# A change to a kernel

A Trainium2 kernel in raw Bass. Each change is traced through the code before it is run; then its result is given, and at the end why.

## The inputs

From the reference program:

~~~python
D_MODEL = 1024
BATCH = 1
SEQ = 512
DEPTH = 2
GLA_HEADS = 4
GLA_DK = 64
GLA_DV = 128
GLA_LOWRANK = 16
GLA_TAU = 16.0
GLA_CHUNK = 64
DIFF_HEADS = 4
DIFF_DQK = 64
DIFF_DV = 128
Q_BLOCK = 128
NUM_BUCKETS = 32
MAX_DISTANCE = 128
S5_GROUPS = 32
S5_GROUP_CH = 16
S5_STATE = 64
S5_WIDTH = S5_GROUPS * S5_GROUP_CH
S5_DT_MIN = 1e-3
S5_DT_MAX = 1e-1
D_FF = 2816
N_BRANCH = 3
ADA_CHUNKS = 9
EPS = 1e-6
GLA_QK_W = GLA_HEADS * GLA_DK
GLA_V_W = GLA_HEADS * GLA_DV
DIFF_QK_W = DIFF_HEADS * 2 * DIFF_DQK
DIFF_V_W = DIFF_HEADS * DIFF_DV
BRANCH_W = 512
SPLIT_WIDTHS = (GLA_QK_W, GLA_QK_W, GLA_V_W, GLA_V_W, GLA_LOWRANK,
                DIFF_QK_W, DIFF_QK_W, DIFF_V_W, S5_WIDTH, N_BRANCH * D_MODEL)
IN_W = 256 + 256 + 512 + 512 + 16 + 512 + 512 + 512 + 512 + 3 * 1024
kernel_name = 'hybrid_gla_diffattn_s5_macaron_block'
~~~

The reference program's inputs, by name, type and shape:

~~~text
x: float32 [1, 512, 1024]
c: float32 [1, 1024]
rel_bias: float32 [32, 8]
w_ada: float32 [2, 1024, 9216]
b_ada: float32 [2, 9216]
norm_pre: float32 [2, 3, 1024]
norm_post: float32 [2, 3, 1024]
ffn1_w_up: float32 [2, 1024, 5632]
ffn1_w_down: float32 [2, 2816, 1024]
ffn2_w_up: float32 [2, 1024, 5632]
ffn2_w_down: float32 [2, 2816, 1024]
w_in: float32 [2, 1024, 6672]
gla_w_alpha: float32 [2, 16, 256]
gla_b_alpha: float32 [2, 256]
gla_norm: float32 [2, 512]
diff_lambda: float32 [2, 4, 64]
diff_norm: float32 [2, 512]
s5_lam_re: float32 [2, 32, 64]
s5_lam_im: float32 [2, 32, 64]
s5_log_step: float32 [2, 32]
s5_b_re: float32 [2, 32, 64, 16]
s5_b_im: float32 [2, 32, 64, 16]
s5_c_re: float32 [2, 32, 16, 64]
s5_c_im: float32 [2, 32, 16, 64]
s5_d: float32 [2, 32, 16]
s5_w_glu: float32 [2, 512, 1024]
s5_b_glu: float32 [2, 1024]
w_branch: float32 [2, 3, 512, 1024]
w_out: float32 [2, 1024, 1024]
~~~

## The kernel

This version passes the check below. Parts that the changes do not touch are left out, as marked.

~~~python
import math
from contextlib import ExitStack
import numpy as np
import concourse.bass as bass
from concourse import mybir
F32 = mybir.dt.float32
F32R = mybir.dt.float32r
BF16 = mybir.dt.bfloat16
I32 = mybir.dt.int32
ALU = mybir.AluOpType
ACT = mybir.ActivationFunctionType
AX_X = mybir.AxisListType.X
P = 128
D_MODEL, SEQ, DEPTH, D_FF = 1024, 512, 2, 2816
KT = D_MODEL // P
FT = D_FF // P
TB = SEQ // P
# ... lines 18 to 46 left out
CHUNKS = 2 * FFN_CHUNKS + len(MIXER)
# ... lines 48 to 56 left out
def mixer_tiles():
    tiles, evac = {}, {"act": 0, "vec": 0, "sub": 0}
    t, ready = 0, FFN_TILES
    order = []
    for i, (name, n, engine) in enumerate(MIXER):
# ... lines 62 to 75 left out
TILES, EMPTIED, READY_BEFORE_FFN2 = mixer_tiles()
# ... lines 77 to 92 left out
DOWN_ORDER = (4, 5, 6, 7, 0, 1, 2, 3)
WIDE_ORDER = tuple(range(KT))
BOUNDARIES = 3 * DEPTH
SQ_SLOTS = 6
# ... lines 97 to 101 left out
        self.sem = ctx.enter_context(nc.semaphore(name))
        self.per_layer, self.head_start = per_layer, head_start
    def of(self, layer, k):
        return layer * self.per_layer + k + self.head_start
class Steps:
    def __init__(self, engine, counter):
        self.engine, self.counter, self.n = engine, counter, 0
# ... lines 109 to 114 left out
def build(nc, x, c, rel_bias, w_ada, b_ada, norm_pre, norm_post, ffn1_w_up, ffn1_w_down, ffn2_w_up, ffn2_w_down,
# ... lines 116 to 118 left out
    with ctx:
# ... lines 120 to 128 left out
        y_sub = at("y_sub", 16, [P, KT, SEQ])
# ... lines 130 to 134 left out
        ones = at("ones", 96.5, [P, P])
# ... lines 136 to 140 left out
        sum_w = at("sum_w", 103, [P, 3, KT, 2])
# ... lines 142 to 154 left out
        post_gain = at("post_gain", 104.375, [P, 24])
# ... lines 156 to 170 left out
        sq_buf = shared("sq_buf", 90, [P, SQ_SLOTS, SEQ])
        cross = at("cross", 32, [P, KT, SEQ])
# ... lines 173 to 246 left out
        mg_hi = shared("mg_hi", 8, [P, KT, SEQ], F32R)
        mg_lo = shared("mg_lo", 74, [P, KT, SEQ], F32R)
        bank = [ctx.enter_context(nc.psum_tensor(f"bank{i}", [P, SEQ], F32)) for i in range(8)]
        bias_dram = nc.dram_tensor("bias_line_dram", (N_MAPS, LINE), F32, kind="Internal").ap()
        bias_copies = nc.dram_tensor("bias_copies_dram", (N_MAPS, BIAS_COPIES, LINE), F32, kind="Internal").ap()
        sums, h_rstd_bank = bank[4], bank[6]
        def y_rstd_bank(q):
            return bank[1 if q == BOUNDARIES - 1 else 5]
        def signal(name, per_layer, head_start=0):
            return Signal(ctx, nc, name, per_layer, head_start)
        def sem(name):
            return ctx.enter_context(nc.semaphore(name))
# ... lines 259 to 265 left out
        silu_done = signal("silu_done", 2 * FT, 2)
        prod_done = signal("prod_done", 2 * FT, 2)
        g_hi_ready = signal("g_hi_ready", 2 * FT)
        g_lo_ready = signal("g_lo_ready", 2 * FT, 2)
# ... lines 270 to 275 stand in the diff
        roots_ready, inverses_ready = sem("roots_ready"), sem("inverses_ready")
        y_rstd_ready, h_rstd_ready = sem("y_rstd_ready"), sem("h_rstd_ready")
        modulated = signal("modulated", KT)
# ... lines 279 to 326 left out
        YG, YS, YGA, YD, MG = 0, 4, 8, 12, 16
# ... lines 328 to 368 left out
        def tile_done(engine, L, t):
            if t.last:
                done = chunk_done[(L * CHUNKS + t.chunk) % 2]
                engine.wait_ge(done.sem, slot_value(done, L * CHUNKS + t.chunk))
            else:
# ... lines 374 to 379 stand in the diff
            return chunk_of(L, f"su{j // 8}") % 2 * 8 + j % 8
        def ada_slots(L, f):
            return range(1) if f == 1 and L == DEPTH - 1 else range(3)
# ... lines 383 to 388 left out
        def _(sp):
            def load(L, s, n, dst, src):
                sp.wait_ge(hi_split[s].sem, hi_split[s].of(L, n - 1))
                sp.wait_ge(lo_split[s].sem, lo_split[s].of(L, n - 1))
                sp.dma_start(dst, src).then_inc(raw_loaded[s].sem, 16)
            def load_ffn(L, f, c0, w_up, w_down):
                def up(j):
                    for half in range(2):
                        s = (c0 + half) % 2
                        n = (c0 + half) // 2 + j + 1
                        src = w_up[L, :, bass.ds(j * 256 + half * D_FF, 256)].rearrange("(k p) n -> p k n", p=P)
                        load(L, s, n, raw[s][:, :].rearrange("p (k n) -> p k n", k=KT), src)
                def ada_round(j):
                    for s in ada_slots(L, f):
# ... lines 403 to 407 left out
                        elif s == 0:
# ... lines 409 to 423 left out
                for j in range(0, FT // 4):
                    for half in range(2):
                        s = (c1 + 1 + half) % 2
                        n = (c1 + 1 + half) // 2 + j + 1
                        src = w_down[L, bass.ds(j * 512 + half * 256 + 256, 256), :].rearrange("(k p) n -> p k n", p=P)
                        load(L, s, n, raw[s][:, :].rearrange("p (k n) -> p k n", k=2), src)
            def load_chunk(L, name):
# ... lines 431 to 441 left out
                elif name[:2] == "wo":
                    load(L, s, ch // 2 + 1, raw[s][:, :].rearrange("p (k n) -> p k n", k=KT),
                         w_out[L, :, 256 * i:256 * i + 256].rearrange("(k p) n -> p k n", p=P))
                else:
                    src = s5_w_glu[L] if name[:3] == "glu" else w_branch[L, {"bg": 0, "bd": 1, "bs": 2}[name[:2]]]
                    load(L, s, ch // 2 + 1, raw[s][:, :].rearrange("p (k n) -> p k n", k=4),
                         src[:, 512 * i:512 * i + 512].rearrange("(k p) n -> p k n", p=P))
# ... lines 449 to 461 left out
            for l in range(DEPTH):
                def row(dst, src):
                    sp.dma_start(dst, src).then_inc(rows_loaded, 16)
# ... lines 465 to 486 left out
            for L in range(DEPTH):
# ... lines 488 to 490 left out
                last = chunk_done[(L * CHUNKS + C_MIX - 1) % 2]
                sp.wait_ge(last.sem, slot_value(last, L * CHUNKS + C_MIX - 1))
# ... lines 493 to 522 left out
        def _(pe):
# ... lines 524 to 526 left out
            def matmul3(dst, hi, lo, rhi, rlo, first, last):
                pe.matmul(dst, hi, rhi, start=first, stop=False)
                pe.matmul(dst, hi, rlo, start=False, stop=False)
                return pe.matmul(dst, lo, rhi, start=False, stop=last)
            def begin_sums(n):
                pe.matmul(sums[:, 0:n], ident[:, :], no_w[:, 0:n], start=True, stop=False)
            def y_square_sums(q, ui, i, m):
                pe.wait_ge(sq_ready.sem, sq_ready.of(q, i + 1))
# ... lines 535 to 541 stand in the diff
                for b in range(TB):
                    x = pe.matmul(sums[:, 8 + b:9 + b], cross[:, m, b * P:(b + 1) * P], cross_w[:, 0:1], start=False, stop=last and b == TB - 1)
                return x
            def cross_total(q, m):
                pe.wait_ge(cross_summed.sem, cross_summed.of(q, KT - 2))
                cross_sums(q, m, False)
            def cross_last(q, m):
                pe.wait_ge(cross_ready.sem, cross_ready.of(q, KT))
# ... lines 550 to 557 left out
                    i = pe.transpose(dst, rstd_pair[:, col + b:col + b + 1].to_broadcast([P, P]), ident[:, :])
                i.then_inc(h_rstd_ready if col else y_rstd_ready, 1)
            def fill(ch, n):
# ... lines 561 to 571 stand in the diff
                    cross_last(q, order[KT - 1])
                    pe.wait_ge(lo_split[ch % 2].sem, slot_value(lo_split[ch % 2], ch))
                    fill(ch, 3)
                pe.wait_ge(inverses_ready, 2 * q + 2)
                rstd_rows(0, q)
                if q < BOUNDARIES - 1:
# ... lines 578 to 581 left out
            def ffn(L, f, c0):
                ui = 2 * f
# ... lines 584 to 599 left out
                def first_up():
                    q = 3 * L + ui
# ... lines 602 to 629 left out
                def ada_columns(j):
                    for s in ada_slots(L, f):
                        pe.wait_ge(ada_step.sem, ada_step.of(L, (ada_index(L, f, j, s) + 1) * KT))
                        for t in range(2):
# ... lines 634 to 637 left out
                            m = pe.matmul(bank[7][:, bass.ds(column, 1)], ada_acc[s][:, t * P:(t + 1) * P],
                                          ones[:, 0:1], start=True, stop=True)
# ... lines 640 to 651 left out
                def down(s, n, kt, first, last):
# ... lines 653 to 655 left out
                    pe.wait_ge(g_lo_ready.sem, g_lo_ready.of(L, i0 + kt + 2))
                    order = [(k, m) for m in DOWN_ORDER for k in range(2)] if last else \
                        [(k, m) for k in range(2) for m in ((4, 5, 6, 7, 0, 1, 2, 3) if first else range(KT))]
                    for k, m in order:
# ... lines 660 to 662 left out
                        if isinstance(kt, int):
                            rh, rl = g_hi[:, kt + k, :], g_lo[:, kt + k, :]
                        else:
                            rh, rl = flat(g_hi[:, cols(kt + k), :]), flat(g_lo[:, cols(kt + k), :])
                        i = matmul3(bank[m][:, :], wh[:, k, m * P:(m + 1) * P], wl[:, k, m * P:(m + 1) * P], rh, rl,
                                    first and k == 0, last and k == 1)
                        if last and k == 1:
# ... lines 670 to 676 stand in the diff
                        norms(L, ui, DOWN_ORDER)
                down(c1 % 2, c1 // 2 + 1, 0, True, False)
                with pe.Fori(0, FT // 4 - 1) as j:
# ... lines 680 to 684 left out
            def bank_free(L, t):
                last = t.before
                if last is not None and last.engine == "sub":
# ... lines 688 to 694 stand in the diff
                hi, lo, n, ready = src or (u_hi, u_lo, KT, None)
                begin, end = part or (0, n)
                if begin == 0:
                    if k == 0:
                        pe.wait_ge(lo_split[s].sem, slot_value(lo_split[s], ch))
                    bank_free(L, t)
                w = 512 if n == 4 else chunk_widths(name)
                hi_slot, lo_slot = (gq_hi, gq_lo) if name == "gq" else (w_hi[s], w_lo[s])
                wh = hi_slot[:, 0:n * w].rearrange("p (k n) -> p k n", k=n)
                wl = lo_slot[:, 0:n * w].rearrange("p (k n) -> p k n", k=n)
                for kt in range(begin, end):
                    if k == 0 and ready is not None:
# ... lines 707 to 712 stand in the diff
                q = 3 * L + 1
                first, second = (chunk_of(L, f"su{i}") % 2 for i in range(2))
                for i in range(2):
# ... lines 716 to 728 left out
                for kt in range(1, KT - 1):
                    pe.wait_ge(u_ready.sem, u_ready.of(q, kt + 1))
                    for t in range(S5_T):
                        dst = bank[t][:, :].rearrange("p (s n) -> p s n", s=2)
                        pe.matmul(dst, u_hi[:, kt, t::S5_T], wh[:, :, kt, :], start=False, stop=False)
                        pe.matmul(dst, u_hi[:, kt, t::S5_T], wl[:, :, kt, :], start=False, stop=False)
                        pe.matmul(dst, u_lo[:, kt, t::S5_T], wh[:, :, kt, :], start=False, stop=False)
# ... lines 736 to 743 left out
            def value_tile(L, name, k, begin=0, end=2 * KT):
                ch = chunk_of(L, name)
                s = ch % 2
                t = TILES[name, k]
# ... lines 748 to 753 left out
                for step in range(begin, end):
                    half, kt = divmod(step, KT)
# ... lines 756 to 758 left out
                    pe.matmul(dst, u_hi[:, kt, tok], wh[:, kt, :], start=kt == 0, stop=False)
                    pe.matmul(dst, u_lo[:, kt, tok], wh[:, kt, :], start=False, stop=False)
                    m = pe.matmul(dst, u_hi[:, kt, tok], wl[:, kt, :], start=False, stop=kt == KT - 1)
                if end == 2 * KT:
                    m.then_inc(chunk_done[s].sem if t.last else tile_ready.sem, 1)
# ... lines 764 to 770 left out
            def turn_u(L, q):
                bk = bank[4 + q % 2]
                if q == 0:
                    t = TILES["su1", 1]
# ... lines 775 to 777 left out
                for i in range(4):
                    m = pe.transpose(bk[:, i * P:(i + 1) * P], su_tok[:, su_at(L, 4 * q + i)].rearrange("p t n -> p (t n)"), ident[:, :])
                m.then_inc(u_turned.sem, 1)
            def turn_in_w(L, q):
# ... lines 782 to 789 left out
                for part in range(2):
                    for i in range(4):
                        m = pe.transpose(bank[4 + 2 * (q % 2) + part][:, i * P:(i + 1) * P],
                                         s5_in_w[:, part, 4 * q + i].rearrange("p t g h -> p (t g h)"), ident[:, :])
                    m.then_inc(wt_turned.sem, 1)
            def kernels(L):
# ... lines 796 to 798 left out
                for q in range(4):
                    for part in range(2):
                        for i in range(4):
                            j = 4 * q + i
                            m = pe.matmul(bank[6][32 * i:32 * i + 32, q * P:(q + 1) * P],
                                          s5_in_w[:, part, j, 0].rearrange("p g h -> p (g h)"),
                                          s5_ct[:, part, j, 0:S5_T].rearrange("p t g n -> p (t g n)"), start=part == 0, stop=part == 1)
                m.then_inc(k_ready.sem, 1)
            def s5_in(L, q):
# ... lines 808 to 811 left out
                for part in range(2):
                    for i in range(4):
                        m = pe.matmul(bank[4 + part][:, i * P:(i + 1) * P], s5_wt[:, q, part, i * P:(i + 1) * P],
                                      s5_u[:, q, i * P:(i + 1) * P], start=True, stop=True)
                m.then_inc(bu_ready.sem, 1)
            def s5_out(L, q):
# ... lines 818 to 822 left out
                for i in range(4):
# ... lines 824 to 826 left out
                    for part in range(2):
                        m = pe.matmul(dst, s5_x[:, part, i, :], s5_ct[:, part, j, 1:].rearrange("p t g n -> p (t g n)"),
                                      start=False, stop=part == 1)
# ... lines 830 to 839 left out
            def gla_alpha(L):
                pe.wait_ge(alpha_loaded.sem, alpha_loaded.of(L, 16))
                pe.wait_ge(emptied["act"].sem, emptied["act"].of(L, TILES["ga", 0].emptied))
# ... lines 843 to 877 left out
            def head_ms(L, hh, bk):
                pe.wait_ge(o_squared.sem, o_squared.of(L, hh + 1))
                pe.wait_ge(o_copied.sem, o_copied.of(L, hh + 1))
                for b in range(TB):
                    m = pe.matmul(bank[bk][:, b:b + 1], o_sq[:, b * P:(b + 1) * P], inv_d[:, 1:2], start=True, stop=True)
                m.then_inc(o_ms.sem, 1)
            def gla_out(L, hd, b):
                t, par = divmod(hd, 2)
                rows = slice(64 * par, 64 * par + 64)
                bk = 6 + hd % 2
# ... lines 888 to 892 left out
                pe.matmul(bank[bk][:, b * P:(b + 1) * P], gv[:, b, hd * P:(hd + 1) * P], att[:, hd % 2, b, :],
                          start=True, stop=False)
                for n in (2 * b, 2 * b + 1):
                    if n:
                        tok = slice(n * GLA_CHUNK, (n + 1) * GLA_CHUNK)
                        m = pe.matmul(bank[bk][:, tok], s_state[rows, t, n, :], gq[rows, t, tok], start=False, stop=n % 2 == 1)
                if b == TB - 1:
                    m.then_inc(o_ready.sem, 1)
            def head_rstd(L, hh, bk):
# ... lines 902 to 904 left out
                spread(bank[bk], 4 * (hh % 4)).then_inc(o_rstd.sem, 1)
# ... lines 906 to 931 left out
            def mixer(L):
# ... lines 933 to 938 left out
                for n, (name, k) in enumerate(SIDE):
                    (value_tile if name[:2] == "gv" else chunk_tile)(L, name, k)
# ... lines 941 to 945 left out
                for name in ("glu1", "glu0"):
                    for k in range(4):
                        chunk_tile(L, name, k, (yg_hi, yg_lo, 4, YG))
                for name in ("bs0", "bs1"):
                    for k in range(4):
                        chunk_tile(L, name, k, (ys_hi, ys_lo, 4, YS))
                gla_alpha(L)
                for k in range(2):
                    chunk_tile(L, "dq0", k)
                for k in range(2):
                    chunk_tile(L, "dq1", k)
                gla_turn_keys(L)
                for k in range(2):
                    chunk_tile(L, "dk0", k)
                gla_states(L, 0)
                chunk_tile(L, "dk1", 0)
                gla_scores(L, 0)
                chunk_tile(L, "dk1", 1)
# ... lines 964 to 977 left out
                for b in range(TB):
                    gla_out(L, 3, b)
                    chunk_tile(L, "gg0", 0, None, part=(2 * b, 2 * b + 2))
                    if b == 1:
                        head_ms(L, 2, 6)
                chunk_tile(L, "gg0", 1, None, part=(0, 3))
                head_ms(L, 3, 7)
                chunk_tile(L, "gg0", 1, None, part=(3, KT))
                for hd in range(2):
                    head_rstd(L, hd, 4 + hd)
                chunk_tile(L, "gg1", 0, None, part=(0, 4))
                for hd in range(2, 4):
                    head_rstd(L, hd, 2 + hd)
                chunk_tile(L, "gg1", 0, None, part=(4, KT))
                diff_scores(L, 0, 0)
                chunk_tile(L, "gg1", 1)
                for i in range(DIFF_HEADS * TB):
# ... lines 995 to 997 left out
                    for name, k in BESIDE_DIFF[i]:
                        chunk_tile(L, name, k, (yga_hi, yga_lo, 4, YGA) if name[0] == "b" else None)
# ... lines 1000 to 1004 left out
                chunk_tile(L, "gd2", 0)
                diff_out(L, DIFF_HEADS - 1)
                chunk_tile(L, "gd2", 1)
                head_ms(L, 4 + DIFF_HEADS - 1, 7)
                chunk_tile(L, "gd3", 0)
                for hd in range(DIFF_HEADS):
                    head_rstd(L, 4 + hd, 4 + hd % 2)
                chunk_tile(L, "gd3", 1)
                for name in ("bd0", "bd1"):
# ... lines 1014 to 1022 stand in the diff
            pe.transpose(bank[7][:, 0:KT], c_row[:, :], ident[0:KT, 0:KT]).then_inc(c_turned, 1)
            pe.wait_ge(x_loaded, 16)
            for m in range(6):
# ... lines 1026 to 1051 left out
            def summed_columns(i):
                n = FIRST_BY_VEC[i]
                pe.wait_ge(first_ada_step, (i + 1) * KT)
                for t in range(2):
                    m = pe.matmul(bank[7][:, 2 * n + t:2 * n + t + 1], first_ada_acc[i][:, t * P:(t + 1) * P], ones[:, 0:1],
# ... lines 1057 to 1070 left out
            pe.matmul(bank[7][:, 2 * n:2 * n + 1], first_ada_acc[4][:, 0:P], ones[:, 0:1], start=True, stop=True).then_inc(first_column, 1)
# ... lines 1072 to 1087 left out
        def _(act):
# ... lines 1089 to 1115 left out
            def modulate(q):
                ui = q % 3
                for m in range(KT):
                    act.wait_ge(modulated.sem, modulated.of(q, m + 1))
                    act.activation(u_hi[:, m, :], mod_buf[:, m % 2, :], ACT.Identity,
                                   bias=ada[:, 24 * ui + m:24 * ui + m + 1]).then_inc(u_hi_ready.sem, 1)
                    if ui == 1 and m == 4:
                        split_gq(q // 3)
                    if ui != 1 and q and m == 4:
# ... lines 1125 to 1134 stand in the diff
                act.wait_ge(raw_loaded[s].sem, 16 * (ch // 2 + 1))
                act.activation(gq_hi[:, :], raw[s][:, :], ACT.Copy).then_inc(hi_split[s].sem, 1)
            def norms(q, second):
                if q < BOUNDARIES - 1:
# ... lines 1139 to 1142 left out
                else:
                    act.wait_ge(sq_summed.sem, sq_summed.of(q, KT))
                act.activation(roots[:, 0:TB], sums[:, 0:2 * TB].rearrange("p (b t) -> p b t", t=2)[:, :, 0], ACT.Sqrt, bias=EPS_COL)\
                   .then_inc(roots_ready, 1)
                if q < BOUNDARIES - 1:
# ... lines 1148 to 1150 left out
            def sines():
                act.wait_ge(theta_ready, 1)
                act.activation(pscr[:, 8], pscr[:, 3], ACT.Sin).then_inc(sines_ready, 1)
                act.activation(pscr[:, 9], pscr[:, 3], ACT.Sin, scale=0.5).then_inc(sines_ready, 1)
# ... lines 1155 to 1157 left out
            def ffn(L, f, c0):
# ... lines 1159 to 1194 left out
                last = c1 + FT // 2 - 1
                q = 3 * L + 2 * f
                if q < BOUNDARIES - 1:
                    split(L, (last + 1) % 2, (last + 1) // 2 + 1)
                for i, m in enumerate(DOWN_ORDER):
                    if i < KT - 1:
                        act.wait_ge(tile_ready.sem, tile_ready.of(L, f * READY_BEFORE_FFN2 + FT + i + 1))
                    else:
                        act.wait_ge(chunk_done[last % 2].sem, slot_value(chunk_done[last % 2], last))
                    y_tile(q, i, m, m)
                    if q % 3 == 2 and q < BOUNDARIES - 1:
                        if i == 1:
                            split_first_half(q, last + 2, c1 + 5)
                        if i == 3:
                            split_second_half(q, last + 2)
                norms(q, last + 2)
            def tile_wait(L, name, k):
                t = TILES[name, k]
                tile_done(act, L, t)
                return bank[t.bank]
            def empty(L, name, k):
# ... lines 1216 to 1220 left out
                elif kind in ("gq", "gk"):
                    ins = act.activation((gq if kind == "gq" else gk)[:, k, :], b[:, :], ACT.Copy)
                elif kind == "ga":
                    act.wait_ge(y_turned.sem, y_turned.of(L, 4))
                    ins = act.activation(a_low[:, :], b[0:LOWRANK, :], ACT.Copy)
                elif kind in ("gv", "dv"):
# ... lines 1227 to 1231 left out
                elif kind == "gr":
                    act.wait_ge(ct_ready.sem, ct_ready.of(L, 1))
                    ins = act.activation(gr[:, 2 * i + k, :], b[:, :], ACT.Silu)
                elif kind == "gs":
# ... lines 1236 to 1238 left out
                    elif m < 6:
# ... lines 1240 to 1243 left out
                elif kind == "gl":
                    ins = act.activation(z_gate[:, k, :], b[:, :], ACT.Sigmoid, bias=vec(L, V_BGLU + 4 + k, V_BGLU + 5 + k))
                elif kind == "dq":
                    ins = act.activation(dq[:, 2 * i + k, :], b[:, :], ACT.Copy, scale=0.125)
                elif kind == "dk":
# ... lines 1249 to 1256 left out
            def keep_c(L):
                act.wait_ge(c_turned_s5.sem, c_turned_s5.of(L, 1))
                for part in range(2):
                    for d in range(2):
                        rows = slice(64 * d, 64 * d + 64)
                        src = bank[6 + part][rows, :].rearrange("p (j g n) -> p j g n", g=2, n=S5_CH)[:, :, d, :]
                        act.activation(s5_c[rows, part], src, ACT.Copy, scale=-1.0 if part else 1.0).then_inc(c_kept.sem, 1)
            def place_b(L):
                act.wait_ge(b_ready.sem, b_ready.of(L, 1))
                act.wait_ge(s5_zeroed.sem, s5_zeroed.of(L, 1))
                for part in range(2):
                    for g in range(2):
                        rows = slice(64 * g, 64 * g + 64)
                        act.activation(s5_in_w[rows, part, :, 0, g, :], s5_b[rows, part], ACT.Copy).then_inc(b_placed.sem, 1)
            def place_c(L):
                act.wait_ge(c_kept.sem, c_kept.of(L, 4))
                act.wait_ge(s5_zeroed.sem, s5_zeroed.of(L, 2))
                for part in range(2):
                    for g in range(2):
                        rows = slice(64 * g, 64 * g + 64)
                        act.activation(s5_ct[rows, part, :, 0, g, :], s5_c[rows, part], ACT.Copy).then_inc(c_placed.sem, 1)
# ... lines 1278 to 1280 left out
            def keep_wt(L, q):
                for part in range(2):
                    act.wait_ge(wt_turned.sem, wt_turned.of(L, 2 * q + part + 1))
                    act.activation(s5_wt[:, q, part, :], bank[4 + 2 * (q % 2) + part][:, :], ACT.Copy).then_inc(wt_kept.sem, 1)
# ... lines 1285 to 1296 left out
            def make_tables(L, q):
                act.wait_ge(turns_ready.sem, turns_ready.of(L, q + 1))
                act.activation(tab_s[:, q % 2, :], tab_c[:, q % 2, :], ACT.Sin, scale=6.283185)
                st.did(act.activation(tab_c[:, q % 2, :], tab_c[:, q % 2, :], ACT.Abs))
                st.wait()
                act.activation(tab_c[:, q % 2, :], tab_c[:, q % 2, :], ACT.Sin, scale=-6.283185, bias=HALF_PI).then_inc(tables_ready.sem, 1)
# ... lines 1303 to 1311 left out
            def split_tile(L, base, k, dst, src):
                act.activation(dst[:, k, :], src, ACT.Copy).then_inc(split_hi.sem, 1)
            def head_squares(L, hh, bk):
                act.wait_ge(o_ready.sem, o_ready.of(L, hh + 1))
                dst = o_head[hh][:, :] if hh < 4 else dq[:, hh - 4, :]
                act.activation(dst, bank[bk][:, :], ACT.Copy).then_inc(o_copied.sem, 1)
                if hh:
                    act.wait_ge(o_ms.sem, o_ms.of(L, hh))
                act.activation(o_sq[:, :], bank[bk][:, :], ACT.Square).then_inc(o_squared.sem, 1)
# ... lines 1321 to 1344 left out
            for b in range(TB):
                if b >= 2:
                    st.wait(back=1)
                st.did(act.activation(x_sq[:, b % 2, :], x_tok[:, b, :], ACT.Square, scale=D_MODEL ** -0.5, accum_out=h_ms[:, b:b + 1]))
# ... lines 1349 to 1363 left out
            for L in range(DEPTH):
# ... lines 1365 to 1386 left out
                for q in range(4):
                    act.wait_ge(emptied["vec"].sem, emptied["vec"].of(L, TILES["glu0", q].emptied))
# ... lines 1389 to 1396 left out
                st.did(act.activation(la[:, :, :], la[:, :, :], ACT.Exp, scale=-1.0))
                st.wait()
                act.activation(la[:, :, :], la[:, :, :], ACT.Ln, bias=1.0).then_inc(alpha_exps.sem, 1)
                for t in range(2):
                    act.wait_ge(decay_sum.sem, decay_sum.of(L, t + 1))
                    act.activation(eb[:, t, :], lb[:, t, :], ACT.Exp, scale=1.0 / GLA_TAU).then_inc(gla_exps.sem, 1)
                    act.activation(la[:, t, :], lb[:, t, :], ACT.Exp, scale=-1.0 / GLA_TAU).then_inc(gla_exps.sem, 1)
                for t in range(2):
                    act.wait_ge(decay_last.sem, decay_last.of(L, t + 1))
                    act.activation(lb[:, t, :], lb[:, t, :], ACT.Exp, scale=1.0 / GLA_TAU).then_inc(gla_exps.sem, 1)
# ... lines 1407 to 1458 left out
                for k in range(4):
                    act.wait_ge(o_normed.sem, o_normed.of(L, 4 + k + 1))
                    if k == 0:
                        t = TILES["bg1", 3]
# ... lines 1463 to 1467 left out
                for m in range(KT):
# ... lines 1469 to 1471 left out
                    split_tile(L, MG, m, mg_hi, merged[:, m, :])
# ... lines 1473 to 1475 left out
                for m in WIDE_ORDER:
                    if m in (2, 4):
                        split_chunk(L, f"wo{m // 2 + 1}")
# ... lines 1479 to 1483 left out
                    t = TILES[f"wo{m // 2}", m % 2]
# ... lines 1485 to 1495 left out
        def _(v):
# ... lines 1497 to 1501 left out
            def stt(o, a, s, b, op0, op1):
                return v.scalar_tensor_tensor(out=o, in0=a, scalar=s, in1=b, op0=op0, op1=op1)
# ... lines 1504 to 1516 left out
            def scale_h(q, m):
                ui = q % 3
                if m >= 2:
                    v.wait_ge(u_ready.sem, u_ready.of(q, m - 1))
                g = KT * ui + m
                stt(mod_buf[:, m % 2, :], h[:, m, :], pre_gain[:, g:g + 1], h_rstd_bank[:, :], MUL, MUL).then_inc(modulated.sem, 1)
            def u_low(q, m):
                ui = q % 3
                v.wait_ge(u_hi_ready.sem, u_hi_ready.of(q, m + 1))
                stt(u_lo[:, m, :], mod_buf[:, m % 2, :], ada[:, 24 * ui + m:24 * ui + m + 1], u_hi[:, m, :].bitcast(F32), ADD, SUB)\
                    .then_inc(u_ready.sem, 1)
            def scale_y(q, m):
                st.did(v.tensor_tensor(y_sub[:, m, :], y_sub[:, m, :], y_rstd_bank(q)[:, :], MUL))
                return st.n
            def add_y(m, scaled):
# ... lines 1532 to 1537 stand in the diff
                    if i in beside:
                        split(0, beside[i] % 2, beside[i] // 2 + 1)
                    if i == {1: 7, 2: 3}.get(q % 3):
# ... lines 1541 to 1548 stand in the diff
                            v.wait_ge(cross_summed.sem, cross_summed.of(q, i - 1))
                        v.tensor_tensor(into, into, cross[:, m, :], ADD).then_inc(cross_summed.sem, 1)
                if q % 3 == 0:
                    split_first_half(q, first + 1)
# ... lines 1553 to 1557 left out
                scaled_ms = sums[:, 0:2 * TB].rearrange("p (b t) -> p b t", t=2)[:, :, 1]
                st.did(v.tensor_tensor(ms_work[:, :], scaled_ms, y_rstd, MUL))
                st.wait()
                st.did(v.tensor_tensor(ms_work[:, :], ms_work[:, :], sums[:, 8:8 + TB], ADD))
                st.wait()
                st.did(v.tensor_tensor(ms_work[:, :], ms_work[:, :], y_rstd, MUL))
                st.wait()
                st.did(v.tensor_tensor(ms_work[:, :], ms_work[:, :], h_ms[:, :], ADD))
# ... lines 1566 to 1571 stand in the diff
                st.did(add_y(0, scaled))
                scaled = scale_y(q, 1)
                v.wait_ge(h_rstd_ready, q + 2)
                added = st.n - 1
                for m in range(KT):
# ... lines 1577 to 1582 left out
                        u_low(q + 1, 0)
                    if m + 2 < KT:
                        scaled = scale_y(q, m + 2)
# ... lines 1586 to 1591 stand in the diff
                v.wait_ge(y_rstd_ready, q + 1)
                before = scale_y(q, 0)
                for m in range(KT):
# ... lines 1595 to 1597 left out
            def ffn(L, f, c0):
# ... lines 1599 to 1648 left out
                if q < BOUNDARIES - 1:
# ... lines 1650 to 1652 left out
            def tile_wait(L, name, k):
                t = TILES[name, k]
# ... lines 1655 to 1665 left out
            def stv(o, a, s, b, op0, op1):
                do(stt(o, a, s, b, op0, op1))
# ... lines 1668 to 1681 left out
            def step_sizes():
                ts(R[0], lst, 1.0 / math.log(2.0), MAGIC, MUL, ADD)
                ts(R[0], R[0], -MAGIC, None, ADD, ALU.bypass)
                stv(R[1], R[0], -LN2_A, lst, MUL, ADD)
                stv(R[1], R[0], -LN2_B, R[1], MUL, ADD)
                ts(R[2], R[1], 1.0 / 5040, None, MUL, ALU.bypass)
                for d in (720, 120, 24, 6, 2, 1):
                    stv(R[2], R[2], 1.0 / d, R[1], ADD, MUL)
                ts(R[2], R[2], 1.0, None, ADD, ALU.bypass)
# ... lines 1691 to 1695 left out
                ts(R[0], R[0], -MAGIC, None, ADD, ALU.bypass)
                for part in (TWO_PI_A, TWO_PI_B, TWO_PI_C):
                    stv(R[3], R[0], -part, R[3], MUL, ADD)
                v.tensor_scalar(R[3], R[3], 3.1415925, -3.1415925, ALU.min, ALU.max).then_inc(theta_ready, 1)
                v.wait_ge(theta_ready, 1)
                ts(phase, R[3], 1.0 / TWO_PI, None, MUL, ALU.bypass)
            def magnitudes():
                tt(R[4], lre, R[2], MUL)
                ts(R[4], R[4], 1.0 / 1024, -1.0, MUL, ALU.max)
                ts(R[5], R[4], 1.0 / 24, None, MUL, ALU.bypass)
# ... lines 1706 to 1709 left out
                ts(mag, R[5], 1.0, None, ADD, ALU.bypass)
            def factors():
# ... lines 1712 to 1728 left out
                ts(lre, R[7], 1.0, None, ADD, ALU.bypass)
# ... lines 1730 to 1738 left out
            def lambdas():
                v.wait_ge(lam_exps, 1)
                for l in range(DEPTH):
                    lam_init = 0.8 - 0.6 * math.exp(-0.3 * l)
                    stv(small[:, 16 + l:17 + l], small[:, 8 + 2 * l:9 + 2 * l], -1.0, small[:, 9 + 2 * l:10 + 2 * l], MUL, ADD)
                    ts(vec_all[:, l, V_NEGLAM:V_END], small[:, 16 + l:17 + l], -lam_init, None, ADD, ALU.bypass)
                    ts(vec_all[:, l, V_DNORM:V_SD], vec_all[:, l, V_DNORM:V_SD], 1.0 - lam_init, None, MUL, ALU.bypass)
            def weighted_sum(slot, acc, wait, step):
                for k in range(KT):
                    w = slot[:, k, :]
                    if k == 0:
                        ins = v.tensor_scalar(acc, w, cond[:, 0:1], None, MUL, ALU.bypass)
                    else:
                        wait(k)
                        ins = stt(acc, w, cond[:, k:k + 1], acc, MUL, ADD)
# ... lines 1754 to 1759 left out
            def pre(L, ui):
                k8 = slice(KT * ui, KT * ui + KT)
                st.did(stt(pre_gain[:, k8], ada[:, 24 * ui + 8:24 * ui + 16], 1.0, vec(L, V_PRE + KT * ui, V_PRE + KT * ui + KT), ADD, MUL))
            def gate(L, ui):
                k8 = slice(KT * ui, KT * ui + KT)
                st.did(stt(post_gain[:, k8], ada[:, 24 * ui + 16:24 * ui + 24], 1.0 if ui == 1 else 0.5,
                           vec(L, V_POST + KT * ui, V_POST + KT * ui + KT), MUL, MUL))
            def sum_weights(ui):
                k8 = slice(KT * ui, KT * ui + KT)
                st.did(stt(sum_w[:, ui, :, 1], post_gain[:, k8], 1.0 / D_MODEL, post_gain[:, k8], MUL, MUL))
# ... lines 1770 to 1927 left out
            def split_tile(L, base, k, lo, hi, src):
                v.wait_ge(split_hi.sem, split_hi.of(L, base + k + 1))
                v.tensor_tensor(lo[:, k, :], src, hi[:, k, :].bitcast(F32), SUB).then_inc(split_lo.sem, 1)
            def head_keep(L, hh, bk):
                v.wait_ge(o_ms.sem, o_ms.of(L, hh + 1))
                v.tensor_copy(ms_heads[:, (hh % 4) * 4:(hh % 4) * 4 + 4], bank[bk][:, 0:TB]).then_inc(o_ms_kept.sem, 1)
            def heads_norm(L, g):
# ... lines 1935 to 1938 left out
                for hd in range(4):
                    hh = 4 * g + hd
                    v.wait_ge(o_rstd.sem, o_rstd.of(L, hh + 1))
                    bk = bank[4 + hd % 2]
# ... lines 1943 to 1947 left out
                    else:
                        stt(dq[:, hd, :], dq[:, hd, :], vec(L, V_DNORM + hd, V_DNORM + hd + 1), bk[:, :], MUL, MUL).then_inc(o_normed.sem, 1)
            def branch_tile(L, name, k, n):
# ... lines 1951 to 1956 left out
                v.wait_ge(emptied["vec"].sem, emptied["vec"].of(L, TILES[name, k].emptied))
# ... lines 1958 to 1960 left out
            def diff_max(L, i):
# ... lines 1962 to 1973 left out
                v.tensor_scalar(sm[:, 2:4], sm[:, 0:2], -1.0, None, MUL, ALU.bypass).then_inc(max_ready.sem, 1)
            def diff_mix(L, i):
# ... lines 1976 to 1985 left out
                stt(pr[:, 0, 0:n], pr[:, 1, 0:n], sm[:, 7:8], pr[:, 0, 0:n], MUL, ADD).then_inc(mix_ready.sem, 1)
# ... lines 1987 to 2022 left out
            for L in range(DEPTH):
# ... lines 2024 to 2059 left out
                for k in range(4):
                    b = tile_wait(L, "glu0", k)
                    v.wait_ge(emptied["act"].sem, emptied["act"].of(L, TILES["glu1", k].emptied))
# ... lines 2063 to 2069 left out
                for k in range(8):
                    b = tile_wait(L, f"bs{k // 4}", k % 4)
                    v.wait_ge(emptied["act"].sem, emptied["act"].of(L, TILES[f"gs{k // 2}", k % 2].emptied))
# ... lines 2073 to 2094 left out
                for t in range(2):
                    v.wait_ge(gla_exps.sem, gla_exps.of(L, 2 * t + 2))
                    stt(gq[:, t, :], gq[:, t, :], GLA_DK ** -0.5, eb[:, t, :], MUL, MUL).then_inc(gla_keys.sem, 1)
# ... lines 2098 to 2175 left out
        def _(pool):
            pool.memset(ident[:, :], 0.0).then_inc(pool_start, 1)
            pool.memset(ones[:, :], 1.0).then_inc(pool_start, 1)
# ... lines 2179 to 2185 left out
            pool.memset(sum_w[:, :, :, 0:1], 1.0 / D_MODEL).then_inc(pool_start, 1)
# ... lines 2187 to 2222 left out
            for L in range(DEPTH):
                last = chunk_done[(L * CHUNKS + C_MIX - 1) % 2]
                pool.wait_ge(last.sem, slot_value(last, L * CHUNKS + C_MIX - 1))
# ... lines 2226 to 2263 left out
~~~

## The check

Each version is built for the chip and then run in the instruction-level simulator with its race detector on. The run must end, and the outputs must be finite and agree with the reference within bounds. A version can fail by a data race, a semaphore race, a deadlock, NaN or inf, wrong values, a read of memory that it has not written, or a refusal by the build. The simulator fills memory that was never written with NaN and refuses most reads of bytes that still belong to an earlier tile.

## Change 1, to the kernel above

~~~diff
--- before.py
+++ after.py
@@ -270,6 +270,8 @@
         y_copied = signal("y_copied", KT)
         sq_ready = signal("sq_ready", KT)
         sq_summed = signal("sq_summed", KT)
+        sq_gathered, gain_ready = signal("sq_gathered", 2 * KT - 3), signal("gain_ready", 1)
+        last_gathered = sem("last_gathered")
         cross_ready = signal("cross_ready", KT)
         cross_summed = signal("cross_summed", KT - 2)
         y_ms_ready, h_ms_ready = sem("y_ms_ready"), sem("h_ms_ready")
@@ -374,6 +376,9 @@
                 engine.wait_ge(tile_ready.sem, tile_ready.of(L, t.ready))
         def second_places(q, s):
             return (w_hi[s], w_lo[s]) if q % 3 == 0 else (second_hi, second_lo)
+        def sq_slot(q, i):
+            return i % 4 if q % 3 == 1 or q == BOUNDARIES - 1 else i % SQ_SLOTS
+        plain_sq, scaled_sq = sq_buf[:, 4, :], sq_buf[:, 5, :]
         def chunk_widths(name):
             return P if name == "ga" else 256
         def su_at(L, j):
@@ -535,7 +540,7 @@
                 if i == 0:
                     begin_sums(3 * TB)
                 for b in range(TB):
-                    x = pe.matmul(sums[:, 2 * b:2 * b + 2], sq_buf[:, i % SQ_SLOTS, b * P:(b + 1) * P], sum_w[:, ui, m, :],
+                    x = pe.matmul(sums[:, 2 * b:2 * b + 2], sq_buf[:, sq_slot(q, i), b * P:(b + 1) * P], sum_w[:, ui, m, :],
                                   start=False, stop=q == BOUNDARIES - 1 and i == KT - 1 and b == TB - 1)
                 x.then_inc(sq_summed.sem, 1)
             def cross_sums(q, m, last):
@@ -561,11 +566,27 @@
                 w = w_hi[ch % 2]
                 for _ in range(n):
                     pe.matmul(bank[7][:, :], w[:, 0:P], w[:, 0:SEQ], start=True, stop=True)
+            def gathered_sums(L, ui):
+                begin_sums(3 * TB)
+                pe.wait_ge(sq_gathered.sem, sq_gathered.of(L, 2 * KT - 3))
+                for b in range(TB):
+                    pe.matmul(sums[:, 2 * b:2 * b + 1], plain_sq[:, b * P:(b + 1) * P], sum_w[:, ui, 0, 0:1], start=False, stop=False)
+                for b in range(TB):
+                    x = pe.matmul(sums[:, 2 * b + 1:2 * b + 2], scaled_sq[:, b * P:(b + 1) * P], ones[:, 0:1], start=False, stop=False)
+                x.then_inc(sq_summed.sem, KT - 1)
+                cross_total(3 * L + ui, 0)
             def norms(L, ui, order):
                 q = 3 * L + ui
                 ch = L * CHUNKS + (FFN_CHUNKS, C_FFN2, CHUNKS)[ui]
-                y_square_sums(q, ui, KT - 2, order[KT - 2])
-                if q < BOUNDARIES - 1:
+                if q == BOUNDARIES - 1:
+                    begin_sums(3 * TB)
+                    pe.wait_ge(last_gathered, KT - 2)
+                    for b in range(TB):
+                        x = pe.matmul(sums[:, 2 * b:2 * b + 1], plain_sq[:, b * P:(b + 1) * P], sum_w[:, ui, 0, 0:1], start=False, stop=False)
+                    x.then_inc(sq_summed.sem, KT - 1)
+                elif ui != 1:
+                    y_square_sums(q, ui, KT - 2, order[KT - 2])
+                if q < BOUNDARIES - 1 and ui != 1:
                     cross_total(q, order[0])
                 y_square_sums(q, ui, KT - 1, order[KT - 1])
                 if q < BOUNDARIES - 1:
@@ -670,7 +691,7 @@
                             n = DOWN_ORDER.index(m)
                             if n < KT - 1:
                                 i.then_inc(tile_ready.sem, 1)
-                                if n:
+                                if n and 3 * L + ui < BOUNDARIES - 1:
                                     y_square_sums(3 * L + ui, ui, n - 1, DOWN_ORDER[n - 1])
                     i.then_inc(chunk_done[s].sem, 1)
                     if last:
@@ -688,7 +709,7 @@
                     pe.wait_ge(sq_ready.sem, sq_ready.of(3 * L + 1, last.emptied))
                 elif last is not None:
                     pe.wait_ge(emptied[last.engine].sem, emptied[last.engine].of(L, last.emptied))
-            def chunk_tile(L, name, k, src=None, part=None):
+            def chunk_tile(L, name, k, src=None, within=None, part=None):
                 ch = chunk_of(L, name)
                 s = ch % 2
                 t = TILES[name, k]
@@ -707,6 +728,8 @@
                         pe.wait_ge(split_lo.sem, split_lo.of(L, ready + kt + 1))
                     m = matmul3(bank[t.bank][:, :], wh[:, kt, k * P:(k + 1) * P], wl[:, kt, k * P:(k + 1) * P],
                                 hi[:, kt, :], lo[:, kt, :], kt == 0, kt == n - 1)
+                    if within and kt == n - 2:
+                        within(L, 1)
                 if end == n:
                     m.then_inc(chunk_done[s].sem if t.last else tile_ready.sem, 1)
             def first_chunks(L):
@@ -1014,9 +1037,7 @@
                     for k in range(4):
                         chunk_tile(L, name, k, (yd_hi, yd_lo, 4, YD))
                 for m in WIDE_ORDER:
-                    chunk_tile(L, f"wo{m // 2}", m % 2, (mg_hi, mg_lo, 8, MG))
-                    if 1 <= m < KT - 1:
-                        y_square_sums(3 * L + 1, 1, m - 1, m - 1)
+                    chunk_tile(L, f"wo{m // 2}", m % 2, (mg_hi, mg_lo, 8, MG), gathered_sums if m == KT - 1 else None)
                 norms(L, 1, WIDE_ORDER)
             pe.wait_ge(const_ready, 4)
             pe.wait_ge(c_loaded, 16)
@@ -1125,10 +1146,23 @@
                         split_third(q)
             def y_tile(q, i, m, bk):
                 g = KT * (q % 3) + m
-                act.activation(y_sub[:, m, :], bank[bk][:, :], ACT.Identity, scale=post_gain[:, g:g + 1]).then_inc(y_copied.sem, 1)
-                if i >= SQ_SLOTS:
+                from_bank = q % 3 == 1 and i == KT - 1
+                last = q == BOUNDARIES - 1
+                if last and i >= 4:
+                    act.wait_ge(last_gathered, max(i - 4, 1))
+                if last and i == KT - 1:
+                    act.activation(sq_buf[:, sq_slot(q, i), :], bank[bk][:, :], ACT.Square).then_inc(sq_ready.sem, 1)
+                if not from_bank:
+                    act.activation(y_sub[:, m, :], bank[bk][:, :], ACT.Identity, scale=post_gain[:, g:g + 1]).then_inc(y_copied.sem, 1)
+                if q % 3 == 1 and i >= 4:
+                    act.wait_ge(sq_gathered.sem, sq_gathered.of(q // 3, 2 * max(i - 4, 1) + 1))
+                elif i >= SQ_SLOTS and not last:
                     act.wait_ge(sq_summed.sem, sq_summed.of(q, i - SQ_SLOTS + 1))
-                act.activation(sq_buf[:, i % SQ_SLOTS, :], bank[bk][:, :], ACT.Square).then_inc(sq_ready.sem, 1)
+                if not (last and i == KT - 1):
+                    act.activation(sq_buf[:, sq_slot(q, i), :], bank[bk][:, :], ACT.Square).then_inc(sq_ready.sem, 1)
+                if from_bank:
+                    act.wait_ge(cross_ready.sem, cross_ready.of(q, KT))
+                    act.activation(y_sub[:, m, :], bank[bk][:, :], ACT.Identity, scale=post_gain[:, g:g + 1]).then_inc(y_copied.sem, 1)
             def split_gq(L):
                 ch = chunk_of(L, "gq")
                 s = ch % 2
@@ -1532,6 +1566,15 @@
                 v.wait_ge(vector_steps, scaled)
                 x = v.tensor_tensor(h[:, m, :], h[:, m, :], y_sub[:, m, :], ADD)
                 return x
+            def gather_squares(q, i):
+                L, sq, weight = q // 3, sq_buf[:, sq_slot(q, i), :], sum_w[:, 1, i, 1:2]
+                v.wait_ge(sq_ready.sem, sq_ready.of(q, i + 1))
+                if i == 0:
+                    v.tensor_scalar(scaled_sq, sq, weight, None, MUL, ALU.bypass).then_inc(sq_gathered.sem, 1)
+                else:
+                    v.wait_ge(sq_gathered.sem, sq_gathered.of(L, 2 * i - 1))
+                    stt(scaled_sq, sq, weight, scaled_sq, MUL, ADD).then_inc(sq_gathered.sem, 1)
+                    v.tensor_tensor(plain_sq, sq_buf[:, sq_slot(q, 0), :] if i == 1 else plain_sq, sq, ADD).then_inc(sq_gathered.sem, 1)
             def boundary(q, order, first, beside):
                 into = cross[:, order[0], :]
                 for i, m in enumerate(order):
@@ -1541,8 +1584,19 @@
                         split_first_half(q, first + 1)
                     if i == {1: 7, 2: 5}.get(q % 3):
                         split_second_half(q, first + 1)
-                    v.wait_ge(y_copied.sem, y_copied.of(q, i + 1))
-                    v.tensor_tensor(cross[:, m, :], y_sub[:, m, :], h[:, m, :], MUL).then_inc(cross_ready.sem, 1)
+                    if q % 3 == 1 and i == KT - 1:
+                        v.wait_ge(gain_ready.sem, gain_ready.of(q // 3, 1))
+                        v.wait_ge(sq_ready.sem, sq_ready.of(q, KT))
+                        v.tensor_tensor(cross[:, m, :], cross[:, m, :], bank[TILES["wo3", 1].bank][:, :], MUL).then_inc(cross_ready.sem, 1)
+                    else:
+                        v.wait_ge(y_copied.sem, y_copied.of(q, i + 1))
+                        v.tensor_tensor(cross[:, m, :], y_sub[:, m, :], h[:, m, :], MUL).then_inc(cross_ready.sem, 1)
+                    if q % 3 == 1 and i < KT - 1:
+                        gather_squares(q, i)
+                    if q % 3 == 1 and i == KT - 2:
+                        last, g = order[KT - 1], KT + order[KT - 1]
+                        v.tensor_scalar(cross[:, last, :], h[:, last, :], post_gain[:, g:g + 1], None, MUL, ALU.bypass)\
+                         .then_inc(gain_ready.sem, 1)
                     if 1 <= i < KT - 1:
                         v.wait_ge(cross_ready.sem, cross_ready.of(q, i + 1))
                         if i > 1:
@@ -1566,6 +1620,7 @@
                 st.wait()
                 v.tensor_tensor(h_ms[:, :], ms_work[:, :], no_w[:, 0:TB], ALU.max).then_inc(h_ms_ready, 1)
                 v.wait_ge(y_rstd_ready, q + 1)
+                v.wait_ge(y_copied.sem, y_copied.of(q, KT))
                 scaled = scale_y(q, 0)
                 v.wait_ge(roots_ready, 2 * q + 3)
                 v.reciprocal(h_rstd, roots[:, TB:]).then_inc(inverses_ready, 1)
@@ -1586,6 +1641,12 @@
                     if m:
                         u_low(q + 1, m)
             def last_boundary(q):
+                for i in range(1, KT - 1):
+                    v.wait_ge(sq_ready.sem, sq_ready.of(q, i + 1))
+                    if i > 1:
+                        v.wait_ge(last_gathered, i - 1)
+                    v.tensor_tensor(plain_sq, sq_buf[:, 0, :] if i == 1 else plain_sq, sq_buf[:, sq_slot(q, i), :], ADD)\
+                     .then_inc(last_gathered, 1)
                 v.wait_ge(roots_ready, 2 * q + 2)
                 v.reciprocal(rstd_pair[:, 0:TB], roots[:, 0:TB]).then_inc(inverses_ready, 1)
                 v.wait_ge(y_copied.sem, y_copied.of(q, KT))
~~~

### Trace

1. The diff, hunk by hunk.
- New semaphores: `sq_gathered` (13 per layer), `gain_ready` (1 per layer), `last_gathered`.
- `sq_slot`: four slots for q % 3 == 1 and for the last boundary. `plain_sq` is slot 4 and `scaled_sq` is slot 5 of `sq_buf`.
- `y_square_sums` reads through `sq_slot`.
- New `gathered_sums`. `norms` gets a branch for the last boundary; both write `sums`, which is `bank[4]`.
- In the down loop, `y_square_sums` is skipped at the last boundary.
- `chunk_tile` gains `within`; the `wo` loop calls `gathered_sums` inside tile m = 7 and no longer calls `y_square_sums`.
- `y_tile` has new waits and, for the mixer's last tile, copies after the square.
- The Vector side gets `gather_squares`, a gain-times-h product for the last tile, a `y_copied` wait, and a gathering loop in `last_boundary`.

2. Counts of `sq_gathered`. Trip i = 0 brings it to 1. Trip i = 1 gives 2 (scaled) and 3 (plain), and trip i gives 2i and 2i + 1. Trip 6 ends at 13 = 2·8 − 3, which matches `signal("sq_gathered", 2 * KT - 3)` and the PE's wait.

3. Slot reuse in the mixer. ACT writes tile i = 4 into slot 0 after `2 * max(i - 4, 1) + 1` = 3. Slot 0 is read by the scaled write of trip 0 and by the plain add of trip 1, which is increment 3. Tile 5 reuses slot 1 after 3, tile 6 reuses slot 2 after 5, tile 7 reuses slot 3 after 7; each is the increment of that slot's last reader. Read-after-write on `scaled_sq` and `plain_sq` is covered by `v.wait_ge(sq_gathered.sem, sq_gathered.of(L, 2 * i - 1))`. The slots hold.

4. Can the mixer's last tile deadlock? ACT squares tile 7 first and raises `sq_ready` to 8. Vector waits on `gain_ready` and on that, multiplies `cross[:, 7, :]` by the bank, and raises `cross_ready` to 8. Only then does ACT copy to `y_sub`. The two engines' reads of that bank are ordered both ways. Inside tile 7, `gathered_sums` waits for 13 gathers and `cross_summed` of 6, which need tiles 0 to 6 only. No cycle appears, and the one PSUM input of the Vector multiply is legal.

5. `sq_summed` in the mixer: the `within` call adds 7 and `y_square_sums(q, ui, KT - 1, ...)` adds 1, giving 8, which matches `signal("sq_summed", KT)`. At the last boundary, 7 + 1 = 8 as well. Other waits on intermediate values are skipped for these boundaries. The counts agree.

6. The mixer's `begin_sums` now runs without the `sq_ready` wait of `y_square_sums` directly ahead of it. Is bank 4 free there? By tile 7 the PE has waited for every `mg` split, which follows the earlier branch work, including `heads_norm`'s reads of `bank[4 + hd % 2]`. In the version before, sums already stood in bank 4 from tile 1 on, so wo tiles 2 to 7 cannot use it. The wo tile banks and the lines of `mixer_tiles` are left out; nothing printed shows a conflict.

7. The last boundary, q = 5. The down projection writes `bank[m]` for all eight m, in `DOWN_ORDER = (4, 5, 6, 7, 0, 1, 2, 3)`. So bank 4 is the first output tile, i = 0, and `sums` is that same bank. ACT reads it twice: `act.activation(y_sub[:, m, :], bank[bk][:, :], ...)` and the Square that raises `sq_ready` to 1.

8. What kept the PE off bank 4 before? With n = 1, `y_square_sums(.., 0, ..)` began with `pe.wait_ge(sq_ready.sem, sq_ready.of(q, i + 1))` and only then ran `begin_sums(3 * TB)`. The wait for 1 ended both ACT reads of bank 4, since the Square comes second on that strict FIFO queue.

9. What keeps it off now? `if n and 3 * L + ui < BOUNDARIES - 1:` is false for 5 < 5, so no `y_square_sums` runs in the loop and its waits go with it. After the last matmul come `i.then_inc(chunk_done[s].sem, 1)` and `norms`, whose first action in the branch is:
`begin_sums(3 * TB)`
`pe.wait_ge(last_gathered, KT - 2)`
The `pe.matmul(sums[:, 0:n], ident..., start=True)` writes bank 4, columns 0 to 11, ahead of the wait.

10. Does another wait order it? The `g_lo_ready` wait in `down` comes before bank 4's closing matmul, so it cannot follow ACT's read, which starts only on the `tile_ready` increment of that matmul. In the loop, three lines (660 to 662) are left out; no printed line there waits on ACT's evacuation. `last_gathered` of 6 would imply `sq_ready` of 7, but it is waited on one instruction too late.

11. Timing may help in practice: seven more tiles' closing matmuls separate the two accesses. That is not an order. The Trainium skill says of PSUM that a TensorE write and a ScalarE read of one bank and quadrant must be kept apart by semaphores, by bank rather than by address, since the hardware does not arbitrate.

12. The rest of the last boundary: ACT's waits are 1, 1, 2, 3 for i = 4 to 7, each covering the last reader of slots 0 to 3. `last_boundary` waits for `i - 1` before each accumulating add. `ones` and `sum_w[..., 0:1]` are set at the start. These close.

13. Weighing: counts, slots and the mixer's handshakes hold. What remains is the write of zeros to bank 4 at q = 5, unordered with ACT's copy and Square of tile m = 4. It stands in every run of the program as a missing edge, whatever the schedule, so the race detector is expected to report it; wrong values would need ACT to lag far behind. The forecast is a data race on bank 4.

Verdict before the run: it fails with a data race (chance of passing: 8 in 100).

### Result

The version failed with a data race.

~~~text
PsumBankConflict: PSUM bank conflict (core 0): PE WRITE(bank4) and the earlier Activation READ(bank4) both use PSUM bank 4, partitions 0-31, and nothing orders them: the earlier instruction is Activation instruction #986 and engine PE is only synchronized with Activation instructions through #983.
Prior Instruction I-16210 : ACT Activation out=[dt.float32@sq_buf_91_set:[[3072, 128], [1, 512]]] in=[dt.float32@bank4_set:[[512, 128], [1, 512]], 0, 1, 0] func=ActivationFunctionType.Square  update:S[sq_ready]++1
Current Instruction I-14237 :  PE Matmult out=[dt.float32@bank4_set:[[512, 128], [1, 12]]] in=[dt.float32@no_w_66_set:[[12, 128], [1, 12]], dt.float32@ident_57_set:[[128, 128], [1, 128]]] start_tensor_calc=True stop_tensor_calc=False tile_size=(128, 128) tile_position=(0, 0) 
~~~

## Trying a fix

Steps 7 to 9 found it: the PE write to bank4, shape [1, 12], is `begin_sums(3 * TB)` at q = 5, and Activation #986 is the Square of tile m = 4; PE is ordered only through #983. The zeroing must follow the `last_gathered` wait. `gathered_sums` zeroes early too.

~~~diff
--- before.py
+++ after.py
@@ -568,6 +568,6 @@
                     pe.matmul(bank[7][:, :], w[:, 0:P], w[:, 0:SEQ], start=True, stop=True)
             def gathered_sums(L, ui):
+                pe.wait_ge(sq_gathered.sem, sq_gathered.of(L, 2 * KT - 3))
                 begin_sums(3 * TB)
-                pe.wait_ge(sq_gathered.sem, sq_gathered.of(L, 2 * KT - 3))
                 for b in range(TB):
                     pe.matmul(sums[:, 2 * b:2 * b + 1], plain_sq[:, b * P:(b + 1) * P], sum_w[:, ui, 0, 0:1], start=False, stop=False)
@@ -580,6 +580,6 @@
                 ch = L * CHUNKS + (FFN_CHUNKS, C_FFN2, CHUNKS)[ui]
                 if q == BOUNDARIES - 1:
+                    pe.wait_ge(last_gathered, KT - 2)
                     begin_sums(3 * TB)
-                    pe.wait_ge(last_gathered, KT - 2)
                     for b in range(TB):
                         x = pe.matmul(sums[:, 2 * b:2 * b + 1], plain_sq[:, b * P:(b + 1) * P], sum_w[:, ui, 0, 0:1], start=False, stop=False)
~~~

`last_gathered` reaches 6 only after Vector has waited for `sq_ready` of 7, so both ACT reads of bank 4 end before the zeroing. The mixer's wait for 13 gathers needs tiles 0 to 6 only, so moving it first adds no cycle. No count or buffer changes. The remaining risk is a second fault at the last boundary, such as the earlier first write of `plain_sq` into shared memory; a pass is likely. Chance of passing: 84 in 100.

The patched version passed the check.

The run confirms that the two moved lines close the reported race and bring no deadlock; the patched version was not run on a chip. The move in `norms` cures the fault by adding the missing order. The move in `gathered_sums` was not tested alone, and the message does not name that place, so it may be more order than needed. Both give up issuing the zeroing before the wait ends.

## Why change 1 failed

Before the change, `y_square_sums` with i = 0 waited for `sq_ready` and only then ran `begin_sums(3 * TB)`, which protected bank 4 from the zeroing. The rule comes from the Trainium skill's page on PSUM: two engines on one bank and quadrant at once raise `PSUM_COLLISION`, without arbitration, so on a chip the run would end with that error, and the colliding read could return wrong data, if the two accesses overlapped; whether they would was not tried.

The trace in hindsight. The forecast was right. Steps 7 to 9 decided it, and they hold. Step 10 rested in part on three left-out lines of the loop; the message settles that doubt, since PE is synchronized with Activation only through #983. Step 6 also leaned on the left-out tile banks; the message names nothing there, and the patched version, which moves the wait in `gathered_sums` as well, does not show whether the mixer needed it.

To carry over. When a change skips a call that contained a wait, check what that wait also protected, here the reuse of a PSUM bank, and that the replacement wait, or some other order, stands before the first write to that bank.
